# A change to a kernel

A Trainium2 kernel in Tile. Each change is traced through the code before it is run; then its result is given, and at the end why.

## The inputs

From the reference program:

~~~python
D_MODEL = 1024
BATCH = 1
SEQ = 512
DEPTH = 2
CTX_LEN = 256
GRID_W = 64
EPS = 1e-6
F32 = jnp.float32
ATT_HEADS = 8
ATT_KV_HEADS = 2
ATT_GROUP = ATT_HEADS // ATT_KV_HEADS
HEAD_DIM = 64
WINDOW = 128
WBLK = 128
ROPE_BASE = 10000.0
ROPE_AXIS_DIM = HEAD_DIM // 2
ROPE_FREQS = ROPE_AXIS_DIM // 2
GLA_HEADS = 4
GLA_DK = 64
GLA_DV = 128
GLA_RANK = 16
GLA_TAU = 16.0
RET_HEADS = 4
RET_DK = 64
RET_DV = 128
CHUNK = 64
N_BRANCH = 3
BRANCH_W = ATT_HEADS * HEAD_DIM
D_FF = 2816
CONV_W = 3
IN_SIZES = (
    ATT_HEADS * HEAD_DIM, ATT_KV_HEADS * HEAD_DIM, ATT_KV_HEADS * HEAD_DIM,
    GLA_HEADS * GLA_DK, GLA_HEADS * GLA_DK, GLA_HEADS * GLA_DV, GLA_HEADS * GLA_DV,
    2 * GLA_RANK,
    RET_HEADS * RET_DK, RET_HEADS * RET_DK, RET_HEADS * RET_DV, RET_HEADS * RET_DV,
    N_BRANCH * D_MODEL,
)
D_IN = sum(IN_SIZES)
kernel_name = 'hybrid_parallel_mixer_dit'
_drawn_inputs = setup_inputs
def setup_inputs(seed: int = 0) -> dict:
    key = jax.random.key(seed)
    ks = jax.random.split(key, 24)
    D = D_MODEL
    def nrm(k, shape, scale):
        return jax.random.normal(k, shape, F32) * scale
    ret_base = jnp.log(-jnp.log(1.0 - 2.0 ** (-5.0 - jnp.arange(RET_HEADS, dtype=F32))))
    return {
        'x': nrm(ks[0], (BATCH, SEQ, D), 1.0),
        'c': nrm(ks[1], (BATCH, D), 1.0),
        'ctx': nrm(ks[2], (BATCH, CTX_LEN, D), 1.0),
        'c_ctx': nrm(ks[3], (D,), 1.0),
        'ada_w': nrm(ks[4], (DEPTH, D, 6 * D), 0.5 * D ** -0.5),
        'ada_b': nrm(ks[5], (DEPTH, 6 * D), 0.02),
        'norm1_g': 1.0 + nrm(ks[6], (DEPTH, D), 0.05),
        'norm2_g': 1.0 + nrm(ks[7], (DEPTH, D), 0.05),
        'w_in': nrm(ks[8], (DEPTH, D, D_IN), D ** -0.5),
        'attn_q_norm_g': 1.0 + nrm(ks[9], (DEPTH, HEAD_DIM), 0.05),
        'attn_k_norm_g': 1.0 + nrm(ks[10], (DEPTH, HEAD_DIM), 0.05),
        'attn_sink': nrm(ks[11], (DEPTH, ATT_HEADS), 0.5),
        'gla_gate_w': nrm(ks[12], (DEPTH, 2, GLA_RANK, GLA_HEADS * GLA_DK), GLA_RANK ** -0.5),
        'gla_gate_b': nrm(ks[13], (DEPTH, 2, GLA_HEADS * GLA_DK), 0.1),
        'gla_out_norm_g': 1.0 + nrm(ks[14], (DEPTH, GLA_DV), 0.05),
        'ret_log_decay': ret_base[None, None, :] + nrm(ks[15], (DEPTH, 2, RET_HEADS), 0.1),
        'ret_out_norm_g': 1.0 + nrm(ks[16], (DEPTH, RET_DV), 0.05),
        'w_branch': nrm(ks[17], (DEPTH, N_BRANCH, BRANCH_W, D), BRANCH_W ** -0.5),
        'w_out': nrm(ks[18], (DEPTH, D, D), D ** -0.5),
        'ffn_up': nrm(ks[19], (DEPTH, D, 2 * D_FF), D ** -0.5),
        'ffn_conv_w': nrm(ks[20], (DEPTH, CONV_W, 2 * D_FF), CONV_W ** -0.5),
        'ffn_conv_b': nrm(ks[21], (DEPTH, 2 * D_FF), 0.02),
        'ffn_down': nrm(ks[22], (DEPTH, D_FF, D), D_FF ** -0.5),
    }
def setup_inputs(seed=0):
    import zlib
    import numpy as np
    out = dict(_drawn_inputs(seed))
    spreads = {}
    factors = {'attn_q_norm_g': 8.0,
     'attn_k_norm_g': 8.0,
     'attn_sink': 8.0,
     'gla_gate_b': 7.836,
     'gla_out_norm_g': 7.313,
     'ret_out_norm_g': 7.05,
     'ffn_conv_b': 6.754,
     'norm2_g': 2.982}
    for name, (base, spread) in spreads.items():
        noise = np.random.default_rng([zlib.crc32(name.encode()), seed]).standard_normal(out[name].shape)
        drawn = base * np.exp(spread * noise) if base else spread * noise
        out[name] = jnp.asarray(drawn.astype(out[name].dtype))
    for name, factor in factors.items():
        out[name] = (out[name] * factor).astype(out[name].dtype)
    return out
~~~

## The kernel

This version passes the check below. Parts that the changes do not touch are left out, as marked.

~~~python
# ... lines 1 to 4 stand in the diff
from concourse import mybir
F32 = mybir.dt.float32
F32R = mybir.dt.float32r
AF = mybir.ActivationFunctionType
ALU = mybir.AluOpType
AX = mybir.AxisListType
PSUM = bass.MemoryType.PSUM
DRAM = bass.MemoryType.DRAM
L, D, KD = 2, 1024, 8
TL, TC = 512, 256
TA = TL + TC
# ... lines 16 to 19 left out
NEG = -1.0e30
# ... lines 21 to 29 stand in the diff
SML = {}
_n = 0
for _name, _w in [("cc", 16), ("adab", 96), ("n1g", 16), ("n2g", 16), ("qg", 2), ("kg", 2),
# ... lines 33 to 54 left out
    cos, sin = np.cos(ang).astype(f), np.sin(ang).astype(f)
# ... lines 56 to 68 left out
    con = np.concatenate([np.asarray(c[k], f) for k in CON], 1)
    ret = np.concatenate([np.maximum(i - j, 0), np.maximum(j - i, 0),
                          np.broadcast_to(i + 1, (128, 128)), np.broadcast_to(128 - i, (128, 128))], 1)
    return np.ascontiguousarray(con, f), np.ascontiguousarray(ret, f)
def pack(a):
    A = {k: np.asarray(v) for k, v in a.items()}
# ... lines 75 to 77 left out
    def units(w):
        K, N = w.shape
        return w.reshape(K // 128, 128, N // 128, 128).transpose(2, 1, 0, 3)
    def rows(v, n=128):
        return np.broadcast_to(v, (n,) + v.shape).reshape(n, -1)
    r = {}
    r["x0"] = kp(np.concatenate([A["x"][0].T, A["ctx"][0].T], 1))
    con, ret = constants()
# ... lines 86 to 98 left out
    pr = rd.reshape(2, 2, 2, 2)
    s["retb"] = np.concatenate([rows(pr[..., 0], 64), rows(pr[..., 1], 64)], 0)
    s["retc"] = np.concatenate([rows(rd[:, 0], 64), rows(rd[:, 1], 64)], 0)
# ... lines 102 to 108 stand in the diff
    r["win"] = np.stack([units(main[l]) for l in range(L)])
    r["wga"] = np.stack([kp(wi[l, :, g0:g0 + 32]) for l in range(L)])
    gw = np.zeros((2, 33, 512), f)
# ... lines 112 to 118 left out
    r["wo"] = np.stack([units(A["w_out"][l]) for l in range(L)])
    r["up"] = np.stack([units(A["ffn_up"][l]) for l in range(L)])
    r["dn"] = np.stack([units(A["ffn_down"][l]) for l in range(L)])
# ... lines 122 to 128 stand in the diff
def shape(k):
    return SHAPES[k]
U_AQ, U_AK, U_AV, U_GQ, U_GK, U_GV, U_GR = 0, 4, 5, 6, 8, 10, 14
U_RQ, U_RK, U_RV, U_RG, U_MG = 18, 20, 22, 26, 30
SWAP = [(i + 16) % 32 for i in range(32)]
FNEXT = {4: 5, 5: 0, 0: 1, 1: 2, 2: 3}
# ... lines 135 to 140 stand in the diff
        self.dbg = dbg or {}
        P = lambda **k: ctx.enter_context(tc.tile_pool(**k))
        self.cp = P(name="cp", bufs=1)
# ... lines 144 to 156 stand in the diff
        return self.sp.tile(list(shape), dt, name=name or f"slot{k}", tag=f"s{k}")
    def pg(self):
        return self.pp.tile([128, 1024], F32, name="pg", tag="pg", bufs=2)
    def psS(self):
        return self.pp.tile([128, 1024], F32, name="ps", tag="ps", bufs=1)
    def pm(self):
        return self.pp.tile([128, 512], F32, name="pm", tag="pm", bufs=2)
    def c(self, name, a=0, b=None):
        lo, hi = CON[name]
        return self.con[:, lo + a: (hi if b is None else lo + b)]
    def s(self, name, a, b=None):
        lo, _ = SML[name]
        return self.sml[:, lo + a: lo + (a + 1 if b is None else b)]
# ... lines 170 to 172 left out
    def weights(self, src, nk, m=128):
        nc = self.nc
        raw = self.wp.tile([128, 8, 128], F32, name="raw", tag="raw", bufs=2)
        hi = self.wp.tile([128, 8, 128], F32R, name="whi", tag="whi", bufs=2)
        lo = self.wp.tile([128, 8, 128], F32R, name="wlo", tag="wlo", bufs=2)
# ... lines 178 to 183 left out
    def product(self, ps, w, nk, h, cols, m=128):
# ... lines 185 to 190 left out
    def split(self, src, hi, lo, eng=None):
        nc = self.nc
        nc.scalar.activation(out=hi, in_=src, func=AF.Copy)
        (eng or nc.vector).tensor_tensor(out=lo, in0=src, in1=hi.bitcast(F32), op=ALU.subtract)
    def setup(self):
        nc, i = self.nc, self.i
# ... lines 197 to 203 stand in the diff
        self.cs = self.cp.tile([128, 8, 32], F32, name="cs")
# ... lines 205 to 207 left out
        self.mod = [self.cp.tile([128, 48, 2], F32, name=f"mod{l}") for l in range(L)]
        self.nsink = self.cp.tile([128, 16], F32, name="nsink")
        nc.vector.tensor_scalar(out=self.nsink, in0=self.s("sink", 0, 16), scalar1=-1.0, scalar2=None, op0=ALU.mult)
        self.lg = self.cp.tile([128, 32], F32, name="lgam")
# ... lines 212 to 232 stand in the diff
        ps = self.psS()
        for k in range(8):
            sq = self.t3("sq")
# ... lines 236 to 238 left out
                nc.tensor.matmul(ps[32 * g:32 * g + 32, lo:hi], self.c("ones32"), sq[:, lo:hi],
                                 start=(k < 4), stop=(k >= 4))
        part = self.t3("part")
# ... lines 242 to 245 left out
        ssq = self.smp.tile([128, 8], F32, name="ssq", tag="nsm")
        for t in range(nt):
            p = pt if t < 4 else pt2
            nc.tensor.transpose(p[:, (t % 4) * 128:(t % 4) * 128 + 128], part[:, t * 128:t * 128 + 128], self.c("ident"))
# ... lines 250 to 256 left out
        rs = self.smp.tile([128, 8], F32, name="rs", tag="nsm")
        nc.scalar.activation(out=rs[:, 0:nt], in_=ssq[:, 0:nt], func=AF.Sqrt, scale=1.0 / D, bias=self.epsD[:, 0:1])
        nc.vector.reciprocal(out=rs[:, 0:nt], in_=rs[:, 0:nt])
# ... lines 260 to 282 stand in the diff
        ps = self.pg()
        self.product(ps, w, 8, h, cols)
        return ps
    def rope(self, dst, src, eng=None):
        nc = self.nc
        sw = self.t2("sw")
        nc.vector.stream_shuffle(out=sw, in_=src, mask=SWAP)
        t = self.t2("rt")
# ... lines 291 to 304 stand in the diff
        qc = A if nq > 512 else A[:1]
        QS = [self.slot(k, [128, 4, TA], F32R, name=f"QS{k}") for k in range(2)]
        KK = self.slot(2, [128, 2, 2, TA], F32R, name="KK")
        Va = self.cp.tile([128, 6, 128], F32, name="Va", tag="Va", bufs=1)
        ssp = self.psS()
        qsb = []
        for n, u in enumerate([U_AK] + list(range(U_AQ, U_AQ + 4))):
            isk = u == U_AK
# ... lines 313 to 319 stand in the diff
                                    scalar2=None, op0=ALU.mult)
            if isk:
                rk = self.head_rs(l, [sq], hi, 64.0 * EPS, 1.0)
# ... lines 323 to 338 left out
            else:
                n = u - U_AQ
                self.rope(raw[:, 0:TL], raw[:, 0:TL])
                for par in range(2):
                    a, b = 64 * par, 64 * (1 - par)
                    hd = 2 * n + par
                    q = QS[hd // 4][:, hd % 4]
                    nc.scalar.activation(out=q[a:a + 64, 0:hi], in_=raw[a:a + 64, 0:hi], func=AF.Copy)
# ... lines 347 to 358 stand in the diff
        ps = self.psS()
        for u, sq in enumerate(sqs):
            for lo in range(0, ncol, 512):
                hi = min(lo + 512, ncol)
                nc.tensor.matmul(ps[32 * u:32 * u + 32, lo:hi], self.c("hsel"), sq[:, lo:hi], start=True, stop=True)
        part = self.t3("part")
# ... lines 365 to 367 left out
        for t0 in range(0, nt, 4):
# ... lines 369 to 374 left out
            nc.scalar.activation(
                out=rs[:, t0:t0 + m, 0:nu, :],
                in_=p[:, 0:m * w].rearrange("p (t u r) -> p t u r", u=nu, r=32)[:, :, :, 0:2],
# ... lines 378 to 387 stand in the diff
        for t in range(nt):
# ... lines 389 to 393 left out
            W = nb * 128 + 256
            blocks = list(range(k0, k1)) + [4, 5]
            ts = slice(t * 128, t * 128 + 128)
# ... lines 397 to 403 stand in the diff
                    ps = self.psS()
# ... lines 405 to 408 left out
                    S = ps[:, c0:768]
# ... lines 410 to 412 left out
                    else:
                        if t == 3:
                            nc.vector.tensor_tensor(out=ps[:, c0:c0 + 128], in0=ps[:, c0:c0 + 128], in1=self.c("band", 0, 128), op=ALU.add)
                            nc.vector.tensor_reduce(out=m0, in_=S, axis=AX.X, op=ALU.max)
                        else:
                            mk = self.c("band", 0, 640) if t > 0 else self.c("band", 128, 640)
                            nc.vector.tensor_tensor_reduce(out=S, in0=S, in1=mk, op0=ALU.add, op1=ALU.max,
# ... lines 420 to 429 stand in the diff
                nc.scalar.activation(out=st[:, 3, :], in_=st[:, 3, :], func=AF.Exp)
                nc.vector.tensor_tensor(out=st[:, 2, :], in0=st[:, 2, :], in1=st[:, 3, :], op=ALU.add)
                nc.vector.reciprocal(out=st[:, 4, :], in_=st[:, 2, :])
# ... lines 433 to 439 stand in the diff
                        nc.tensor.transpose(pt[:, n * 128:n * 128 + 128], pr[n][:, b * 128:b * 128 + 128], self.c("ident"))
                    T = self.t2("PT")
                    if b % 2:
                        nc.vector.tensor_copy(out=T, in_=pt)
                    else:
                        nc.scalar.activation(out=T, in_=pt, func=AF.Copy)
# ... lines 446 to 455 stand in the diff
        qc = A if nq > 512 else A[:1]
        nqc = qc[-1][1]
        gqk = self.slot(4, [128, 2, 2, TA], name="gqk")
        gv = self.slot(3, [128, 6, 512], name="gv")
        ga = self.cp.tile([33, TA], F32, name="ga", tag="ga", bufs=1)
        w = self.weights(self.i["wga"][l], 8, m=32)
        ps = self.pg()
        self.product(ps, w, 8, h, A, m=32)
        nc.vector.memset(ga[32:33, :], 1.0)
        nc.scalar.activation(out=ga[0:32, :], in_=ps[0:32, 0:TA], func=AF.Copy)
        gw = self.cp.tile([33, 512], F32, name="gw", tag="gd", bufs=1)
        nc.sync.dma_start(out=gw, in_=self.i["gw"][l])
# ... lines 468 to 484 stand in the diff
        og = self.dp.tile([6, 128, 512], F32, name=f"og{l}")
        ssq = self.smp.tile([128, 6, 4], F32, name="gss", tag="oss", bufs=1)
        nc.vector.memset(S[0:64, 4], 0.0)
        nc.vector.memset(S[64:128, 5], 0.0)
        for t in FORDER:
# ... lines 490 to 498 left out
            nc.tensor.matmul(p[:, 0:256], self.c("tsf"), lg[:, t, 0:256], start=True, stop=True)
            nc.tensor.matmul(p[:, 256:512], self.c("tsb"), lg[:, t, 256:512], start=True, stop=True)
# ... lines 501 to 504 left out
                nc.tensor.transpose(pk[:, pa * 128:pa * 128 + 128], gqk[:, 1, pa, ts], self.c("ident"))
# ... lines 506 to 511 left out
            nc.vector.tensor_tensor(
                out=ke.rearrange("p (h d c) -> p h d c", h=4, d=2),
                in0=e.rearrange("p (d h c) -> p h d c", h=4, d=2),
# ... lines 515 to 521 stand in the diff
                nc.vector.scalar_tensor_tensor(out=d, in0=S[64:128, t, hd, :], scalar=E[64:128, t, hd, 1:2], in1=d,
                                               op0=ALU.mult, op1=ALU.add)
        order = FORDER if nq > 512 else FORDER[2:]
        for t in order:
            ts = slice(t * 128, t * 128 + 128)
# ... lines 527 to 530 left out
                    nc.tensor.matmul(p[:, o:o + 128], lg[:, t, o:o + 128], self.c("tcb" if d else "tcf"), start=True, stop=True)
# ... lines 532 to 535 left out
            for src, ee, dst, eng in ((0, ec, qs, nc.vector), (1, en, ks, nc.gpsimd)):
                for d in range(2):
                    for par in range(2):
                        r = slice(64 * par, 64 * par + 64)
                        eng.tensor_tensor(
                            out=dst[64 * d:64 * d + 64].rearrange("p (pa par t) -> p par pa t", pa=2, par=2)[:, par],
# ... lines 542 to 547 stand in the diff
                    r = slice(64 * d, 64 * d + 64)
# ... lines 549 to 551 left out
            for d, dst in ((0, at), (1, ab)):
                nc.vector.scalar_tensor_tensor(
# ... lines 554 to 556 left out
                    op0=ALU.min, op1=ALU.mult)
            nc.gpsimd.tensor_tensor(out=at, in0=at, in1=ab, op=ALU.add)
# ... lines 559 to 566 stand in the diff
        for hd in range(4):
# ... lines 568 to 578 left out
        for hd in range(4):
# ... lines 580 to 585 left out
        sq = self.t2("osq")
        nc.scalar.activation(out=sq, in_=p, func=AF.Square)
        nc.vector.tensor_reduce(out=ssq[:, t, :], in_=sq.rearrange("p (h v) -> p h v", h=4), axis=AX.X, op=ALU.add)
    def ret_cols(self, l, h, nq):
        nc = self.nc
        A = [(0, 512), (512, 768)]
        qc = A if nq > 512 else A[:1]
        nqc = qc[-1][1]
        rqk = self.slot(0, [128, 2, 2, TA], name="rqk")
        rv = self.slot(1, [128, 6, 512], name="rv")
        for n in range(4):
# ... lines 597 to 603 stand in the diff
                ps = self.unit(l, u0 + p, h, cols)
# ... lines 605 to 611 stand in the diff
        nc.sync.dma_start(out=rc[:, 0:512], in_=self.i["rcon"])
        ga = lambda d, hd: self.lg[:, 8 * l + 4 * d + hd:8 * l + 4 * d + hd + 1]
        Dt = self.cp.tile([128, 4, 128], F32, name="Dt", tag="gd", bufs=1)
        qt = self.cp.tile([128, 2, 2, 128], F32, name="qt", tag="qt")
        kt = self.cp.tile([128, 4, 2], F32, name="kt", tag="kt")
        sd = self.cp.tile([128, 4], F32, name="sd", tag="sd")
        tmp = self.t2("dtmp")
        for d, dst in ((0, Dt), (1, tmp.rearrange("p (h t) -> p h t", h=4))):
            for hd in range(4):
                nc.scalar.activation(out=dst[:, hd, :], in_=rc[:, 128 * d:128 * d + 128], func=AF.Exp, scale=ga(d, hd))
            nc.vector.tensor_tensor(out=dst, in0=dst, in1=self.c("mkb" if d else "mkf").unsqueeze(1).to_broadcast([128, 4, 128]), op=ALU.mult)
        nc.vector.tensor_tensor(out=Dt, in0=Dt, in1=tmp.rearrange("p (h t) -> p h t", h=4), op=ALU.add)
        for d in range(2):
            for pa in range(2):
                j = 16 + 4 * l + 2 * d + pa
                nc.scalar.activation(out=qt[:, d, pa, :], in_=rc[:, 256 + 128 * d:384 + 128 * d], func=AF.Exp,
                                     scale=self.lg[:, j:j + 1])
        nc.vector.tensor_tensor(out=kt.rearrange("p h d -> p d h"), in0=self.c("pos").rearrange("p (d h) -> p d h", d=2),
                                in1=self.lg[:, 8 * l:8 * l + 8].rearrange("p (d h) -> p d h", d=2), op=ALU.mult)
# ... lines 631 to 638 stand in the diff
        ssq = self.smp.tile([128, 6, 4], F32, name="rss", tag="rss", bufs=1)
        nc.vector.memset(S[0:64, 4], 0.0)
        nc.vector.memset(S[64:128, 5], 0.0)
        for t in FORDER:
            ts = slice(t * 128, t * 128 + 128)
            pk = self.pm()
            for pa in range(2):
                nc.tensor.transpose(pk[:, pa * 128:pa * 128 + 128], rqk[:, 1, pa, ts], self.c("ident"))
            ke = self.t2("ke")
            nc.vector.tensor_tensor(
                out=ke.rearrange("p (h d c) -> p h d c", h=4, d=2),
# ... lines 650 to 656 stand in the diff
                nc.vector.scalar_tensor_tensor(out=d, in0=S[64:128, t, hd, :], scalar=sd[64:128, hd:hd + 1], in1=d,
                                               op0=ALU.mult, op1=ALU.add)
        order = FORDER if nq > 512 else FORDER[2:]
        for t in order:
            ts = slice(t * 128, t * 128 + 128)
# ... lines 662 to 673 left out
            at = self.t2("at")
            hv = lambda v: v.rearrange("p (pa par t) -> p par pa t", pa=2, par=2)
# ... lines 676 to 696 stand in the diff
        rs = self.smp.tile([128, 6, 4], F32, name="ors", tag="ors", bufs=1)
        nc.scalar.activation(out=rs[:, 0:nt], in_=ssq[:, 0:nt], func=AF.Sqrt, scale=1.0 / 128, bias=self.epsD[:, 0:1])
        nc.vector.reciprocal(out=rs[:, 0:nt], in_=rs[:, 0:nt])
        for t in range(nt):
            ts = slice(t * 128, t * 128 + 128)
            o = self.t2("ol")
            nc.sync.dma_start(out=o, in_=og[t])
            ov = o.rearrange("p (h v) -> p h v", h=4)
            nc.vector.tensor_tensor(out=ov, in0=ov, in1=rs[:, t].unsqueeze(2).to_broadcast([128, 4, 128]), op=ALU.mult)
            p = self.pm()
            for hd in range(4):
                nc.tensor.transpose(p[:, 128 * hd:128 * hd + 128], ov[:, hd, :], self.c("ident"))
            y = self.t2("y")
            for hd in range(4):
# ... lines 711 to 717 stand in the diff
        for d in range(8):
            ps = self.unit(l, U_MG + 8 * z + d, h, cols)
            sg = self.t3("sg")
            nc.scalar.activation(out=sg[:, 0:n], in_=ps[:, 0:n], func=AF.Tanh, scale=0.5)
            w = self.weights(self.i["wbr"][l, z, d], 4)
            ps = self.pg()
            self.product(ps, w, 4, y, cols)
            m = M[d // 4][:, d % 4, 0:n]
            if z == 0:
                nc.vector.scalar_tensor_tensor(out=m, in0=sg[:, 0:n], scalar=1.0, in1=ps[:, 0:n], op0=ALU.add, op1=ALU.mult)
# ... lines 728 to 733 stand in the diff
            nc.vector.scalar_tensor_tensor(out=X(d)[:, lo:hi], in0=ps[:, lo:hi], scalar=gate(d, v), in1=xin[:, lo:hi],
                                           op0=ALU.mult, op1=ALU.add)
    def layer(self, l, x, xd):
        nc = self.nc
        A = [(0, 512), (512, 768)]
        last = l == L - 1
# ... lines 740 to 777 stand in the diff
            w = self.weights(self.i["wo"][l, d], 8)
            ps = self.pg()
            self.product(ps, w, 8, lambda k, part: (mh if part == 0 else ml)[:, k, :], cols)
            xin = self.t3("xin")
# ... lines 782 to 787 stand in the diff
            al = [self.slot(k, [128, 4, TA], F32R, name=f"al{k}") for k in (4, 5)]
            for t in range(t0, t1):
                ab = []
                for half in range(2):
# ... lines 792 to 799 left out
                    for lo, hi in cols:
                        nc.vector.scalar_tensor_tensor(out=acc[:, lo + 1:hi], in0=ps[:, lo:hi - 1], scalar=cw(0),
                                                       in1=acc[:, lo + 1:hi], op0=ALU.mult, op1=ALU.add)
                        nc.vector.scalar_tensor_tensor(out=acc[:, lo:hi - 1], in0=ps[:, lo + 1:hi], scalar=cw(2),
                                                       in1=acc[:, lo:hi - 1], op0=ALU.mult, op1=ALU.add)
                    ab.append(acc)
# ... lines 806 to 811 stand in the diff
                w = self.weights(self.i["dn"][l, d, :, t0 * 128:t1 * 128], ng)
                ps = self.pg()
# ... lines 814 to 824 left out
    def run(self):
# ... lines 826 to 828 left out
# ... lines 829 to 835 stand in the diff
# ... lines 836 to 848 left out
~~~

## The check

Each version is built for the chip and then run in the instruction-level simulator with its race detector on. The run must end, and the outputs must be finite and agree with the reference within bounds. A version can fail by a data race, a semaphore race, a deadlock, NaN or inf, wrong values, a read of memory that it has not written, or a refusal by the build. The simulator fills memory that was never written with NaN and refuses most reads of bytes that still belong to an earlier tile. Tile gives a tile its slot at its first write; tiles of one tag take their slots in the order in which the code first writes them, while other ready work may be reordered; a deadlock over slots is found when the kernel is built.

## Change 1, to the kernel above

~~~diff
--- before.py
+++ after.py
@@ -1,4 +1,5 @@
 from contextlib import ExitStack
+from itertools import chain
 import numpy as np
 import concourse.bass as bass
 import concourse.tile as tile
@@ -21,9 +22,9 @@
 GROUPS = [(0, 8), (8, 15), (15, 22)]
 CON = {}
 _n = 0
-for _name, _w in [("ident", 128), ("tcf", 128), ("tcb", 128), ("tsf", 128), ("tsb", 128),
-                  ("mkf", 128), ("mkb", 128), ("band", 640), ("cos", 512), ("sin", 512),
-                  ("hsf", 2), ("hsb", 2), ("pos", 8), ("ones32", 32), ("hsel", 32), ("sel2", 2)]:
+for _name, _w in [("ident", 128), ("ones32", 32), ("hsel", 32), ("sel2", 2), ("hsf", 2), ("hsb", 2), ("pos", 8),
+                  ("cos", 512), ("sin", 512), ("band", 640), ("tcf", 128), ("tcb", 128), ("tsf", 128),
+                  ("tsb", 128), ("mkf", 128), ("mkb", 128)]:
     CON[_name] = (_n, _n + _w)
     _n += _w
 NCON = _n
@@ -102,7 +103,10 @@
     s["cw"] = A["ffn_conv_w"].reshape(2, 3, 44, 128).transpose(3, 0, 2, 1).reshape(128, 264)
     s["cb"] = A["ffn_conv_b"].reshape(2, 44, 128).transpose(2, 0, 1).reshape(128, 88)
     r["sml"] = np.concatenate([s[k] for k in SML], 1)
-    r["ada"] = np.stack([units(A["ada_w"][l]) for l in range(L)])
+    r["ada"] = units(A["ada_w"][0][:, :2048])
+    adt = A["ada_w"].transpose(0, 2, 1).reshape(2, 48, 128, 2, 512)
+    r["adv"] = adt.transpose(0, 3, 1, 2, 4)
+    r["crow"] = rows(np.stack([A["c"][0], A["c_ctx"]]).reshape(2, 2, 512).transpose(1, 0, 2))
     wi = A["w_in"]
     g0 = 512 + 128 + 128 + 256 + 256 + 512 + 512
     main = np.concatenate([wi[:, :, :g0], wi[:, :, g0 + 32:]], 2)
@@ -122,7 +126,7 @@
     return {k: np.ascontiguousarray(v.reshape(shape(k))) for k, v in r.items()}
 SHAPES = {
     "x0": (128, KD * TA), "con": (128, NCON), "rcon": (128, 512), "sml": (128, NSML),
-    "ada": (L, 48, 128, 1024), "win": (L, 54, 128, 1024), "wga": (L, 128, 256), "gw": (L, 33, 512),
+    "ada": (16, 128, 1024), "adv": (L, 2, 48, 128, 512), "crow": (128, 2048), "win": (L, 54, 128, 1024), "wga": (L, 128, 256), "gw": (L, 33, 512),
     "wbr": (L, 3, 8, 128, 512), "wo": (L, 8, 128, 1024), "up": (L, 44, 128, 1024),
     "dn": (L, 8, 128, NFF * 128),
 }
@@ -135,6 +139,25 @@
 BNEXT = {5: 4, 4: 3, 3: 2, 2: 1, 1: 0}
 FORDER = [4, 5, 0, 1, 2, 3]
 BORDER = [5, 4, 3, 2, 1, 0]
+def mingle(a, b, n, drain=True):
+    for c in a:
+        yield c
+        for _ in range(n):
+            c = next(b, None)
+            if c is None:
+                break
+            yield c
+    if drain:
+        yield from b
+def weave(main, side=iter(()), rate=0.0, drain=True):
+    due = 0.0
+    for c in main:
+        due += rate * c
+        while due >= 1.0:
+            next(side, None)
+            due -= 1.0
+    for _ in side if drain else ():
+        pass
 class Prog:
     def __init__(self, tc, ctx, ins, out, dbg=None):
         self.tc, self.nc, self.i, self.out = tc, tc.nc, ins, out
@@ -144,13 +167,15 @@
         self.hp = P(name="hp", bufs=1)
         self.wp = P(name="wp", bufs=2)
         self.sp = P(name="sp", bufs=1)
-        self.t3p = P(name="t3p", bufs=8)
+        self.t3p = P(name="t3p", bufs=4)
         self.t2p = P(name="t2p", bufs=6)
         self.smp = P(name="smp", bufs=2)
         self.pp = P(name="pp", bufs=2, space=PSUM)
         self.dp = P(name="dp", bufs=1, space=DRAM)
     def t3(self, name, n=TA, dt=F32):
         return self.t3p.tile([128, n], dt, name=name, tag="t3")
+    def tP(self, name):
+        return self.t3p.tile([128, TA], F32, name=name, tag="P")
     def t2(self, name, shape=(128, 512), dt=F32):
         return self.t2p.tile(list(shape), dt, name=name, tag="t2")
     def slot(self, k, shape, dt=F32, name=None):
@@ -197,7 +222,9 @@
         self.con = self.cp.tile([128, NCON], F32, name="con")
         self.sml = self.cp.tile([128, NSML], F32, name="sml")
         nc.scalar.dma_start(out=self.sml, in_=i["sml"])
-        nc.scalar.dma_start(out=self.con, in_=i["con"])
+        n1 = CON["cos"][0]
+        nc.scalar.dma_start(out=self.con[:, 0:n1], in_=i["con"][:, 0:n1])
+        self.con_rest = lambda: nc.scalar.dma_start(out=self.con[:, n1:], in_=i["con"][:, n1:])
         self.epsD = self.cp.tile([128, 2], F32, name="eps")
         nc.vector.memset(self.epsD[:, 0:1], EPS)
         nc.vector.memset(self.epsD[:, 1:2], 64.0 * EPS)
@@ -212,21 +239,47 @@
         a, b = SML["reta"][0], SML["retc"][1]
         nc.scalar.activation(out=self.lg, in_=self.sml[:, a:b], func=AF.Exp)
         nc.vector.tensor_scalar(out=self.lg, in0=self.lg, scalar1=-1.0, scalar2=None, op0=ALU.mult)
-    def ada(self, l, tiles):
-        nc = self.nc
-        for t in tiles:
-            raw = self.wp.tile([128, 8, 128], F32, name="ra", tag="raw", bufs=2)
-            nc.sync.dma_start(out=raw.rearrange("p a b -> p (a b)"), in_=self.i["ada"][l, t])
-            ps = self.pm()
+    def ada(self, l, tiles, raws=None):
+        nc = self.nc
+        for n, t in enumerate(tiles):
+            if raws and n < len(raws):
+                raw = raws[n]
+            else:
+                raw = self.wp.tile([128, 8, 128], F32, name="ra", tag="raw", bufs=2)
+                nc.sync.dma_start(out=raw.rearrange("p a b -> p (a b)"), in_=self.i["ada"][t])
+            ps = self.pg()
             for k in range(8):
                 g = k % 4
                 nc.tensor.matmul(ps[32 * g:32 * g + 32, 0:128], self.cs[:, k, :], raw[:, k, :],
                                  start=(k < 4), stop=(k >= 4))
             sb = self.smp.tile([128, 128], F32, name="adsb", tag="adsb", bufs=1)
             nc.vector.tensor_copy(out=sb, in_=ps[:, 0:128])
-            nc.tensor.matmul(ps[:, 256:258], sb, self.c("sel2"), start=True, stop=True)
-            nc.vector.tensor_scalar(out=self.mod[l][:, t, :], in0=ps[:, 256:258],
+            nc.tensor.matmul(ps[:, 512:514], sb, self.c("sel2"), start=True, stop=True)
+            nc.vector.tensor_scalar(out=self.mod[l][:, t, :], in0=ps[:, 512:514],
                                     scalar1=self.s("adab", 48 * l + t), scalar2=None, op0=ALU.add)
+            yield 1.0
+    def ada_rows(self, l, jobs):
+        nc = self.nc
+        junk = self.t2("junk")
+        for hf in range(2):
+            cr = []
+            for v in range(2):
+                t = self.t2("crow")
+                nc.sync.dma_start(out=t, in_=self.i["crow"][:, 1024 * hf + 512 * v:1024 * hf + 512 * v + 512])
+                nc.scalar.activation(out=t, in_=t, func=AF.Silu)
+                cr.append(t)
+            for t, nv in jobs:
+                raw = self.t2("adr")
+                nc.sync.dma_start(out=raw, in_=self.i["adv"][l, hf, t])
+                for v in range(nv):
+                    m = self.mod[l][:, t, v:v + 1]
+                    acc = self.smp.tile([128, 1], F32, name="aacc", tag="aacc") if hf else m
+                    nc.vector.scalar_tensor_tensor(out=junk, in0=raw, scalar=1.0, in1=cr[v], op0=ALU.mult, op1=ALU.mult,
+                                                   accum_out=acc)
+                    if hf:
+                        nc.vector.scalar_tensor_tensor(out=m, in0=m, scalar=self.s("adab", 48 * l + t), in1=acc,
+                                                       op0=ALU.add, op1=ALU.add)
+                yield 1.0
     def norm(self, x, gname, l, sh0, sc0, ncol):
         nc = self.nc
         segs = [(0, 512)] + ([(512, ncol)] if ncol > 512 else [])
@@ -260,23 +313,21 @@
         pb = self.psS()
         for t in range(nt):
             nc.tensor.transpose(pb[:, t * 128:t * 128 + 128], rs[:, t:t + 1].to_broadcast([128, 128]), self.c("ident"))
-        rb = self.t3("rb")
-        nc.scalar.activation(out=rb[:, 0:ncol], in_=pb[:, 0:ncol], func=AF.Copy)
         A = self.smp.tile([128, 8, 2], F32, name="A", tag="A")
         nv = len(segs)
-        nc.vector.scalar_tensor_tensor(
-            out=A, in0=self.mod[l][:, sc0:sc0 + 8, :], scalar=1.0,
-            in1=self.s(gname, 8 * l, 8 * l + 8).unsqueeze(2).to_broadcast([128, 8, 2]),
-            op0=ALU.add, op1=ALU.mult)
         hh = self.hp.tile([128, 8, TA], F32R, name="hh", tag="hh")
         hl = self.hp.tile([128, 8, TA], F32R, name="hl", tag="hl")
         for k in range(8):
             h = self.t3("h")
-            nc.vector.tensor_tensor(out=h[:, 0:ncol], in0=x(k), in1=rb[:, 0:ncol], op=ALU.mult)
+            nc.vector.tensor_scalar(out=A[:, k, 0:len(segs)], in0=self.mod[l][:, sc0 + k, 0:len(segs)], scalar1=1.0,
+                                    scalar2=self.s(gname, 8 * l + k), op0=ALU.add, op1=ALU.mult)
             for v, (lo, hi) in enumerate(segs):
-                nc.vector.tensor_scalar(out=h[:, lo:hi], in0=h[:, lo:hi], scalar1=A[:, k, v:v + 1],
-                                        scalar2=self.mod[l][:, sh0 + k, v:v + 1], op0=ALU.mult, op1=ALU.add)
-            self.split(h[:, 0:ncol], hh[:, k, 0:ncol], hl[:, k, 0:ncol])
+                nc.vector.scalar_tensor_tensor(out=h[:, lo:hi], in0=x(k)[:, lo:hi], scalar=A[:, k, v:v + 1],
+                                               in1=pb[:, lo:hi], op0=ALU.mult, op1=ALU.mult)
+                sh = self.mod[l][:, sh0 + k, v:v + 1]
+                nc.scalar.activation(out=hh[:, k, lo:hi], in_=h[:, lo:hi], func=AF.Identity, bias=sh)
+                nc.vector.scalar_tensor_tensor(out=hl[:, k, lo:hi], in0=h[:, lo:hi], scalar=sh,
+                                               in1=hh[:, k, lo:hi].bitcast(F32), op0=ALU.add, op1=ALU.subtract)
         return lambda k, part: (hh if part == 0 else hl)[:, k, :]
     def unit(self, l, u, h, cols):
         w = self.weights(self.i["win"][l, u], 8)
@@ -291,14 +342,12 @@
         nc.vector.tensor_tensor(out=t, in0=src, in1=self.c("cos"), op=ALU.mult)
         nc.gpsimd.tensor_tensor(out=sw, in0=sw, in1=self.c("sin"), op=ALU.mult)
         nc.vector.tensor_tensor(out=dst, in0=t, in1=sw, op=ALU.add)
-    def to_tokens(self, dst, src, tiles):
-        nc = self.nc
-        for g in range(0, len(tiles), 4):
-            ts = tiles[g:g + 4]
-            p = self.pm()
-            for n, t in enumerate(ts):
-                nc.tensor.transpose(p[:, n * 128:n * 128 + 128], src[:, t * 128:t * 128 + 128], self.c("ident"))
-            nc.scalar.activation(out=dst(ts), in_=p[:, 0:len(ts) * 128].rearrange("p (t c) -> p t c", c=128), func=AF.Copy)
+    def to_tokens(self, dst, src):
+        nc = self.nc
+        p = self.pg()
+        for t in range(6):
+            nc.tensor.transpose(p[:, t * 128:t * 128 + 128], src[:, t * 128:t * 128 + 128], self.c("ident"))
+        nc.scalar.activation(out=dst, in_=p[:, 0:TA].rearrange("p (t c) -> p t c", c=128), func=AF.Copy)
     def att_cols(self, l, h, nq):
         nc = self.nc
         A = [(0, 512), (512, 768)]
@@ -313,7 +362,7 @@
             cols = A if isk else qc
             hi = cols[-1][1]
             ps = self.unit(l, u, h, cols)
-            sq = self.t3("sq")
+            sq = self.tP("sq")
             nc.scalar.activation(out=sq[:, 0:hi], in_=ps[:, 0:hi], func=AF.Square)
             raw = self.t3("qraw")
             nc.vector.tensor_scalar(out=raw[:, 0:hi], in0=ps[:, 0:hi], scalar1=self.s("kg" if isk else "qg", l),
@@ -347,12 +396,14 @@
                     nc.vector.tensor_tensor(out=q[b:b + 64, 0:hi], in0=raw[a:a + 64, 0:hi],
                                             in1=q[a:a + 64, 0:hi].bitcast(F32), op=ALU.subtract)
                 qsb.append(sq)
+            yield 7.0
         rq = self.head_rs(l, qsb, qc[-1][1], EPS, 1.0 / 64)
         ps = self.unit(l, U_AV, h, A)
         v = self.t3("v")
         nc.scalar.activation(out=v, in_=ps[:, 0:TA], func=AF.Copy)
-        self.to_tokens(lambda ts: Va[:, ts[0]:ts[-1] + 1, :], v, list(range(6)))
-        return QS, KK, Va, rq
+        self.to_tokens(Va, v)
+        self.att = QS, KK, Va, rq
+        yield 7.0
     def head_rs(self, l, sqs, ncol, eps, scale):
         nc = self.nc
         nt, nu = ncol // 128, len(sqs)
@@ -378,10 +429,11 @@
                 func=AF.Sqrt, scale=scale, bias=b)
         nc.vector.reciprocal(out=rs[:, 0:nt, 0:nu, :], in_=rs[:, 0:nt, 0:nu, :])
         return rs
-    def att_mix(self, l, QS, KK, Va, rq, nq):
-        nc = self.nc
+    def att_mix(self, l, nq):
+        nc = self.nc
+        QS, KK, Va, rq = self.att
         nt = nq // 128
-        oa = self.dp.tile([128, 4, TA], F32, name=f"oa{l}")
+        oa = self.oa = self.dp.tile([128, 4, TA], F32, name=f"oa{l}")
         nrq = self.smp.tile([128, 6, 8], F32, name="nrq", tag="nrq", bufs=1)
         nc.vector.tensor_scalar(out=nrq[:, 0:nt], in0=rq.rearrange("p t u r -> p t (u r)")[:, 0:nt], scalar1=-1.0, scalar2=None, op0=ALU.mult)
         rqv = rq.rearrange("p t u r -> p t (u r)")
@@ -397,7 +449,11 @@
             for sg in range(2):
                 heads = [2 * sg, 2 * sg + 1, 4 + 2 * sg, 5 + 2 * sg]
                 st = self.smp.tile([128, 5, 4], F32, name="st", tag="st")
-                pr = []
+                if sg:
+                    pr = [self.tP("P") for _ in range(4)]
+                else:
+                    p4 = self.slot(5, [128, 4, TA], name="P4")
+                    pr = [p4[:, n, :] for n in range(4)]
                 for n, hd in enumerate(heads):
                     kv = hd // 4
                     q = QS[kv][:, hd % 4, ts]
@@ -420,10 +476,9 @@
                                                            scale=1.0, scalar=-BIG, accum_out=m0)
                     nc.vector.tensor_scalar(out=st[:, 1, n:n + 1], in0=m0, scalar1=nrq[:, t, hd:hd + 1],
                                             scalar2=self.nsink[:, 8 * l + hd:8 * l + hd + 1], op0=ALU.mult, op1=ALU.min)
-                    p = self.t3("P")
-                    nc.scalar.activation(out=p[:, 0:W], in_=S, func=AF.Exp, scale=rqv[:, t, hd:hd + 1],
+                    nc.scalar.activation(out=pr[n][:, 0:W], in_=S, func=AF.Exp, scale=rqv[:, t, hd:hd + 1],
                                          bias=st[:, 1, n:n + 1], accum_out=st[:, 2, n:n + 1])
-                    pr.append(p)
+                    yield
                 for g in range(2):
                     nc.vector.tensor_tensor(out=st[:, 3, 2 * g:2 * g + 2], in0=st[:, 1, 2 * g:2 * g + 2],
                                             in1=self.s("sink", 8 * l + heads[2 * g], 8 * l + heads[2 * g] + 2), op=ALU.add)
@@ -433,7 +488,8 @@
                 for n in range(4):
                     nc.vector.tensor_scalar(out=pr[n][:, 0:W], in0=pr[n][:, 0:W], scalar1=st[:, 4, n:n + 1],
                                             scalar2=None, op0=ALU.mult)
-                po = self.psS()
+                po = self.pm()
+                yield
                 for b, kb in enumerate(blocks):
                     pt = self.pm()
                     for n in range(4):
@@ -446,10 +502,10 @@
                     for kv in range(2):
                         nc.tensor.matmul(po[64 * kv:64 * kv + 64, 0:256], Va[:, kb, 64 * kv:64 * kv + 64],
                                          T[:, 256 * kv:256 * kv + 256], start=(b == 0), stop=(b == len(blocks) - 1))
+                    yield
                 o = self.smp.tile([128, 256], F32, name="osb", tag="osb", bufs=1)
                 nc.scalar.activation(out=o, in_=po[:, 0:256], func=AF.Copy)
                 nc.sync.dma_start(out=oa[:, 2 * sg:2 * sg + 2, ts], in_=o.rearrange("p (g q) -> p g q", q=128))
-        return oa
     def gla_cols(self, l, h, nq):
         nc = self.nc
         A = [(0, 512), (512, 768)]
@@ -468,17 +524,21 @@
         for p in range(2):
             ps = self.unit(l, U_GK + p, h, A)
             nc.scalar.activation(out=gqk[:, 1, p, :], in_=ps[:, 0:TA], func=AF.Copy)
+            yield 7.0
         for n in range(4):
             ps = self.unit(l, U_GV + n, h, A)
             v = self.t3("v")
             nc.scalar.activation(out=v, in_=ps[:, 0:TA], func=AF.Copy)
-            self.to_tokens(lambda ts: gv[:, ts[0]:ts[-1] + 1, n * 128:n * 128 + 128], v, list(range(6)))
+            self.to_tokens(gv[:, :, n * 128:n * 128 + 128], v)
+            yield 7.0
         for p in range(2):
             ps = self.unit(l, U_GQ + p, h, qc)
             nc.scalar.activation(out=gqk[:, 0, p, 0:nqc], in_=ps[:, 0:nqc], func=AF.Copy, scale=0.125)
-        return gqk, gv, ga, gw
-    def gla_mix(self, l, gqk, gv, ga, gw, nq):
-        nc = self.nc
+            yield 7.0
+        self.gla = gqk, gv, ga, gw
+    def gla_mix(self, l, nq):
+        nc = self.nc
+        gqk, gv, ga, gw = self.gla
         lg = self.slot(5, [128, 6, 512], name="lg")
         S = self.slot(2, [128, 6, 4, 128], name="Sg")
         E = self.smp.tile([128, 6, 4, 2], F32, name="E", tag="E", bufs=1)
@@ -515,7 +575,9 @@
                 in1=pk[:, 0:256].rearrange("p (h c) -> p h c", h=4).unsqueeze(2).to_broadcast([128, 4, 2, 64]),
                 op=ALU.mult)
             nc.scalar.activation(out=E[:, t], in_=pk[:, 256:264].rearrange("p (h e) -> p h e", h=4), func=AF.Exp)
+            yield
             self.states(S, t, ke, gv, lambda hd: E[0:64, t, hd, 1:2])
+            yield
         for t in BORDER[1:-1]:
             for hd in range(4):
                 d = S[64:128, BNEXT[t], hd, :]
@@ -542,6 +604,7 @@
                             in0=gqk[r, src, :, ts],
                             in1=ee[r].rearrange("p (d pa t) -> p d pa t", d=2, pa=2)[:, d],
                             op=ALU.mult)
+            yield
             ps = self.psS()
             for d in range(2):
                 for hd in range(4):
@@ -559,8 +622,10 @@
             sc = self.t2("sc")
             nc.gpsimd.tensor_tensor(out=sc.rearrange("p (h v) -> p h v", h=4), in0=S[:, t],
                                     in1=E[:, t, :, 0:1].to_broadcast([128, 4, 128]), op=ALU.mult)
+            yield
             self.out_tile(t, at, qs, sc, gv, og, ssq)
-        return og, ssq
+            yield
+        self.gout = og, ssq
     def states(self, S, t, ke, v, dec):
         nc = self.nc
         p = self.pm()
@@ -597,7 +662,8 @@
             ps = self.unit(l, U_RV + n, h, A)
             v = self.t3("v")
             nc.scalar.activation(out=v, in_=ps[:, 0:TA], func=AF.Copy)
-            self.to_tokens(lambda ts: rv[:, ts[0]:ts[-1] + 1, n * 128:n * 128 + 128], v, list(range(6)))
+            self.to_tokens(rv[:, :, n * 128:n * 128 + 128], v)
+            yield 7.0
         for which, u0, cols, sc in ((1, U_RK, A, 0.125), (0, U_RQ, qc, 1.0)):
             for p in range(2):
                 n = cols[-1][1]
@@ -605,7 +671,8 @@
                 dst = rqk[:, which, p, :]
                 nc.scalar.activation(out=dst[:, 0:n], in_=ps[:, 0:n], func=AF.Copy, scale=sc)
                 self.rope(dst[:, 0:TL], dst[:, 0:TL])
-        return rqk, rv
+                yield 7.0
+        self.ret = rqk, rv
     def ret_tables(self, l):
         nc = self.nc
         rc = self.t3("rc")
@@ -631,8 +698,9 @@
         nc.scalar.activation(out=kt, in_=kt, func=AF.Exp)
         nc.scalar.activation(out=sd, in_=self.lg[:, 24 + 4 * l:28 + 4 * l], func=AF.Exp, scale=128.0)
         return Dt, qt, kt, sd
-    def ret_mix(self, l, rqk, rv, tab, nq):
-        nc = self.nc
+    def ret_mix(self, l, tab, nq):
+        nc = self.nc
+        rqk, rv = self.ret
         Dt, qt, kt, sd = tab
         S = self.slot(3, [128, 6, 4, 128], name="Sr")
         orr = self.dp.tile([6, 128, 512], F32, name=f"or{l}")
@@ -650,7 +718,9 @@
                 in0=kt.unsqueeze(3).to_broadcast([128, 4, 2, 64]),
                 in1=pk[:, 0:256].rearrange("p (h c) -> p h c", h=4).unsqueeze(2).to_broadcast([128, 4, 2, 64]),
                 op=ALU.mult)
+            yield
             self.states(S, t, ke, rv, lambda hd: sd[0:64, hd:hd + 1])
+            yield
         for t in BORDER[1:-1]:
             for hd in range(4):
                 d = S[64:128, BNEXT[t], hd, :]
@@ -676,21 +746,25 @@
             nc.vector.tensor_tensor(
                 out=hv(at), in0=p.rearrange("p (par pa t) -> p par pa t", par=2, pa=4)[:, :, 0:2],
                 in1=hv(Dt.rearrange("p h t -> p (h t)")), op=ALU.mult)
+            yield
             self.out_tile(t, at, qs, S[:, t].rearrange("p h v -> p (h v)"), rv, orr, ssq)
-        return orr, ssq
+            yield
+        self.rout = orr, ssq
     def gates(self, l, u0, gname, h, cols):
         nc = self.nc
         n = cols[-1][1]
-        G = []
+        G = self.G = []
         for hd in range(4):
             ps = self.unit(l, u0 + hd, h, cols)
-            g = self.t3("G")
+            g = self.tP("G")
             nc.scalar.activation(out=g[:, 0:n], in_=ps[:, 0:n], func=AF.Silu)
             nc.vector.tensor_scalar(out=g[:, 0:n], in0=g[:, 0:n], scalar1=self.s(gname, l), scalar2=None, op0=ALU.mult)
             G.append(g)
-        return G
-    def finish(self, l, og, ssq, G, nq, slots):
-        nc = self.nc
+            yield n / 98.0
+    def finish(self, l, out, nq, slots):
+        nc = self.nc
+        og, ssq = out
+        G = self.G
         nt = nq // 128
         yh = self.slot(slots[0], [128, 4, TA], F32R, name="yh")
         yl = self.slot(slots[1], [128, 4, TA], F32R, name="yl")
@@ -711,7 +785,8 @@
                 nc.vector.tensor_tensor(out=y[:, 128 * hd:128 * hd + 128], in0=p[:, 128 * hd:128 * hd + 128],
                                         in1=G[hd][:, ts], op=ALU.mult)
             self.split(y.rearrange("p (h t) -> p h t", h=4), yh[:, :, ts], yl[:, :, ts])
-        return lambda k, part: (yh if part == 0 else yl)[:, k, :]
+            yield
+        self.y = lambda k, part: (yh if part == 0 else yl)[:, k, :]
     def branch(self, l, z, h, y, M, cols):
         nc = self.nc
         n = cols[-1][1]
@@ -728,6 +803,7 @@
             else:
                 nc.vector.scalar_tensor_tensor(out=sg[:, 0:n], in0=sg[:, 0:n], scalar=1.0, in1=ps[:, 0:n], op0=ALU.add, op1=ALU.mult)
                 nc.gpsimd.tensor_tensor(out=m, in0=m, in1=sg[:, 0:n], op=ALU.add)
+            yield n / 65.0
     def residual(self, X, d, xin, ps, gate, segs):
         nc = self.nc
         for v, (lo, hi) in enumerate(segs):
@@ -740,38 +816,34 @@
         nq = TL if last else TA
         cols = A[:1] if last else A
         h = self.norm(x, "n1g", l, 0, 8, TA)
-        QS, KK, Va, rq = self.att_cols(l, h, nq)
-        oa = self.att_mix(l, QS, KK, Va, rq, nq)
-        gqk, gv, ga, gw = self.gla_cols(l, h, nq)
-        og, gss = self.gla_mix(l, gqk, gv, ga, gw, nq)
+        big = l == 0
+        weave(self.att_cols(l, h, nq))
+        weave(self.gla_cols(l, h, nq), self.att_mix(l, nq), 1.6 if big else 1.2)
+        weave(self.ret_cols(l, h, nq), self.gla_mix(l, nq), 0.55 if big else 0.5)
         tab = self.ret_tables(l)
-        rqk, rv = self.ret_cols(l, h, nq)
-        orr, rss = self.ret_mix(l, rqk, rv, tab, nq)
-        G = self.gates(l, U_GR, "gng", h, cols)
-        if l == 0:
-            self.ada(0, range(16, 48))
+        weave(self.gates(l, U_GR, "gng", h, cols), self.ret_mix(l, tab, nq), 0.9)
         M = [self.slot(k, [128, 4, TA], name=f"M{k}") for k in (2, 4)]
         oh = self.slot(5, [128, 4, TA], F32R, name="oh")
         ol = self.slot(0, [128, 4, TA], F32R, name="ol")
         for k in range(4):
             o = self.t3("oin")
-            nc.sync.dma_start(out=o[:, 0:nq], in_=oa[:, k, 0:nq])
+            nc.sync.dma_start(out=o[:, 0:nq], in_=self.oa[:, k, 0:nq])
             self.split(o[:, 0:nq], oh[:, k, 0:nq], ol[:, k, 0:nq])
-        self.branch(l, 0, h, lambda k, part: (oh if part == 0 else ol)[:, k, :], M, cols)
-        y = self.finish(l, og, gss, G, nq, (1, 3))
-        G = self.gates(l, U_RG, "rng", h, cols)
-        self.branch(l, 1, h, y, M, cols)
-        y = self.finish(l, orr, rss, G, nq, (0, 5))
-        self.branch(l, 2, h, y, M, cols)
-        if l == 0:
-            self.ada(1, range(48))
+        weave(self.branch(l, 0, h, lambda k, part: (oh if part == 0 else ol)[:, k, :], M, cols),
+              self.finish(l, self.gout, nq, (1, 3)), 0.1)
+        fill = self.ada_rows(0, [(t, 2) for t in range(16, 48)]) if big else iter(())
+        y = self.y
+        weave(self.gates(l, U_RG, "rng", h, cols))
+        weave(mingle(self.branch(l, 1, h, y, M, cols), fill, 4, False), self.finish(l, self.rout, nq, (0, 5)), 0.1)
+        weave(mingle(self.branch(l, 2, h, self.y, M, cols), fill, 4))
         mh = self.hp.tile([128, 8, TA], F32R, name="mh", tag="hh")
         ml = self.hp.tile([128, 8, TA], F32R, name="ml", tag="hl")
         for k in range(8):
             self.split(M[k // 4][:, k % 4, 0:nq], mh[:, k, 0:nq], ml[:, k, 0:nq])
         mod = self.mod[l]
         g1 = self.smp.tile([128, 8, 2], F32, name="g1", tag="g1")
-        nc.vector.tensor_scalar(out=g1, in0=mod[:, 16:24, :], scalar1=0.5, scalar2=None, op0=ALU.mult)
+        nv = len(cols)
+        nc.vector.tensor_scalar(out=g1[:, :, 0:nv], in0=mod[:, 16:24, 0:nv], scalar1=0.5, scalar2=None, op0=ALU.mult)
         Xs = [self.slot(k, [128, 4, TA], name=f"X{k}") for k in (1, 3)]
         X = lambda k: Xs[k // 4][:, k % 4, :]
         for d in range(8):
@@ -782,6 +854,7 @@
             nc.sync.dma_start(out=xin[:, 0:nq], in_=xd[:, d, 0:nq])
             self.residual(X, d, xin, ps, lambda d, v: g1[:, d, v:v + 1], cols)
         h2 = self.norm(lambda k: X(k)[:, 0:nq], "n2g", l, 24, 32, nq)
+        fill = self.ada_rows(1, [(t, 2 if t < 16 else 1) for t in range(48)]) if l == 0 else iter(())
         for g, (t0, t1) in enumerate(GROUPS):
             ng = t1 - t0
             ah = [self.slot(k, [128, 4, TA], F32R, name=f"ah{k}") for k in (0, 2)]
@@ -806,6 +879,8 @@
                 a, b = ab
                 nc.scalar.activation(out=a[:, 0:nq], in_=a[:, 0:nq], func=AF.Silu)
                 nc.vector.tensor_tensor(out=a[:, 0:nq], in0=a[:, 0:nq], in1=b[:, 0:nq], op=ALU.mult)
+                for _ in range(5):
+                    next(fill, None)
                 k = t - t0
                 self.split(a[:, 0:nq], ah[k // 4][:, k % 4, 0:nq], al[k // 4][:, k % 4, 0:nq])
             for d in range(8):
@@ -829,7 +904,15 @@
         Xs = [self.slot(k, [128, 4, TA], name=f"X{k}") for k in (1, 3)]
         for s in range(2):
             nc.sync.dma_start(out=Xs[s], in_=x0[:, 4 * s:4 * s + 4, :])
-        self.ada(0, [t for k in range(8) for t in (8 + k, k)])
+        first = [t for k in range(8) for t in (8 + k, k)]
+        raws = []
+        for n, k in enumerate((0, 2, 4, 5)):
+            big = self.slot(k, [128, 3, 8, 128], name="aw")
+            for j in range(3):
+                nc.sync.dma_start(out=big[:, j].rearrange("p k c -> p (k c)"), in_=self.i["ada"][first[3 * n + j]])
+                raws.append(big[:, j])
+        self.con_rest()
+        weave(self.ada(0, first, raws))
         x, xd = (lambda k: Xs[k // 4][:, k % 4, :]), x0
         for l in range(L):
             x, xd = self.layer(l, x, xd)
~~~

### Trace

1. The diff in order.
   - `chain` import.
   - `CON` reorder.
   - `ada` cut to 16 units; `adv` and `crow` inputs added.
   - `mingle` and `weave`.
   - `t3p` goes from 8 to 4 buffers, plus tag "P".
   - `con` loaded by two DMAs.
   - `ada` becomes a generator on `pg` columns 0:128 and 512:514. `ada_rows` is new, on t2 and "aacc".
   - `norm` reads `pb` in PSUM directly.
   - `to_tokens` uses one `pg`.
   - `sq`, `P` and `G` move to `tP`; P4 goes in slot 5; `po` moves from `psS` to `pm`.
   - Stages yield and pass results on `self`.
   - `layer` interleaves them, `g1` is narrowed, and FFN tiles advance `fill`.
   - `run` preloads 12 ada units into slots 0, 2, 4, 5.

2. Constants. Does any name move away from its data? `constants()` concatenates `c[k] for k in CON`, so data follows the table. The first part is 128+32+32+2+2+2+8 = 206 columns, ending at cos. It holds ident, ones32, hsel, sel2, hsf, hsb and pos. `ada` needs only `sel2`, and `con_rest()` stands before the first `weave` in `run`. Both halves are written before layer 0.

3. First ada. `units` of a 1024×2048 matrix gives (16,128,8,128), matching `(16,128,1024)`. `first` is 8,0,9,1,…,15,7. Slots give n=0..11, as `3*n+j` runs 0..11; trips 12..15 use tag raw. Each `big` is 3·8·128 = 3072 words, equal to 4·768, so the slots do not grow. X sits in slots 1 and 3, untouched. The product goes to bank 0 of `pg`; k=0..3 starts quadrants 0..3 and k=4..7 adds there. The sel2 product goes to column 512, the second bank, two fp32 columns. It cannot clear bits in the first bank.

4. `ada_rows` layout. `transpose(0,2,1)` gives (2,6144,1024), reshaped to [l,t,p,hf,c], then (l,hf,t,p,c). `adv[l,hf,t]` is [128,512] with output channel on partitions. `crow` is [hf,v,c], at 1024·hf+512·v, inside 2048. For t=16, v=0, hf=0 the accumulator is written into `m`; at hf=1 `m = (m + adab) + acc`. Both halves and the bias are counted once. `m` is written before it is read. The accumulator is taken as the sum along the row; the printed code has no other use of it on `scalar_tensor_tensor`, so a small doubt stays.

5. Does `fill` finish in time? Layer 0: 32 jobs × 2 halves = 64 yields. Branch 1 yields 8 times with 4 each, 32; branch 2 takes the other 32 and `mingle` drains past the last yield. `g1` follows. Layer 1's fill has 96 yields; 22 FFN tiles × 5 = 110 calls, so the last `mod` write precedes layer 1's norm. For t≥16 only v=0 is written. Layer 1 `g1` reads `0:nv` with nv=1, and norm2 has one segment. The last residual's gate lines are left out; the printed `residual` asks only for v in its segments.

6. t2 slots. `ada_rows` holds junk and two crow tiles across yields: 3 of 6. A raw is released before its yield. `finish(rout)` adds `o` and `y`: 5 at a yield-free stretch. At hf=1 the old crow tiles have had their last read, and raw is free, so two new ones fit. In `gla_mix` qs, ks or qs, at, sc may be held at a yield; `rope` adds sw and rt: at most 5. No tile waits on a later release.

7. "P" and t3 slots. `att_cols`: K's sq is consumed by `head_rs` before four q squares fill "P", and those are consumed by the second `head_rs`. `att_mix` with sg=1 takes four, freed at the transposes; sg=0 uses slot 5. Four G are held until `finish(gout)` drains, then `gates(U_RG)` takes four. Printed t3 users hold one or two (raw, v, sg, a/b accumulators, sq with part). Four suffices for the printed ones.

8. `po` on `pm`, bufs=2: does a held `po` starve `pt`? First writes go pt0, po, pt1, …; pt0 is released after T is copied, pt1 takes that slot, and every later pt the same, while po keeps the other. Strict rotation would block pt2, but the passing code's `norm` held `rb` across eight `h` tiles of one eight-buffer tag, the eighth `h` being first written by an instruction that reads `rb`, so slots come from whichever is free. In the weave `gla_cols` uses only `pg`, since `to_tokens` moved there. Nothing else claims `pm` while `po` is open.

9. `po` accumulation: kv 0 writes partitions 0-63 and kv 1 64-127, each with start at b=0. Per the Trainium skill's PSUM page a clear reaches the bank over written quadrants only, so the two groups keep apart, and the pt transposes are in another bank.

10. Shared slots under weaving.
    - Att holds 0,1,2 and P4 in 5; `gla_cols` takes 4,3.
    - `gla_mix` takes 5,2 after att drains; `ret_cols` takes 0,1.
    - `ret_mix` takes 3 after gv's last read. M takes 2,4.
    - oh/ol take 5,0. `finish` takes 1,3 beside branch 0, which reads 5,0; then 0,5 beside branch 1, which reads 1,3.

    No two live together.

11. Late binding. `self.att`, `self.gla`, `self.ret` are each set before the side generator's first `next`. `self.G` is read at the first `next` of `finish`: gout's finish drains before `gates(U_RG)` rebinds it. `y = self.y` is taken before the second finish resets it; branch 2 receives `self.y` after that drain. `ret_tables` reuses tag gd only after `gla_mix` drains its `gw`.

12. `norm`. `A[:, k, 0:nv]` is (1+scale)·g, with a [128,1] `s(...)`. `h = x·A·pb` has one PSUM input, columns 0:512 and 512:768, one bank each. ScalarE gives h+shift into hh; VectorE computes (h+shift)−hh. Same mathematics. The one `psS` buffer is held to the loop's end and no other `psS` is asked for meanwhile.

13. `to_tokens`: six transposes fill 768 columns, each within one bank (4 then 2); the destinations are [128,6,128]. In `states`, `out_tile` and branch, data passes only through tiles, so Tile orders it. SBUF growth is the small "aacc" alone; t3p still has eight 3072-byte buffers.

14. No fault follows. The riskiest new access is `po` held in a two-buffer `pm`; it closes with `to_tokens` taking `self.pg()` and pt released after each copy to T. Residual doubts are the accumulator's meaning and left-out lines using t3. The forecast is a pass.

Verdict before the run: it passes the check (chance of passing: 84 in 100).

### Result

The version passed the check.

## Why change 1 passed

A near version deadlocked:

~~~text
DeadlockException: Deadlock detected!
Tile ga_12972 (needed by I-13028, InstMemset from kernel.py::494) is waiting for a slot of tag 'ga' (without tag= or offset=, a tile's tag is its name) of pool 'cp' (bufs=1); all of that tag's slots are held by ga_1041.
Tile kt_12949 (needed by I-12967, InstTensorTensor from kernel.py::670) is waiting for a slot of tag 'kt' (without tag= or offset=, a tile's tag is its name) of pool 'cp' (bufs=1); all of that tag's slots are held by kt_1018.
[cut]
~~~

From that version to this one (the hunks that bear on the fault; 14 others are left out):

~~~diff
--- before.py
+++ after.py
@@ -792,11 +818,8 @@
         h = self.norm(x, "n1g", l, 0, 8, TA)
         big = l == 0
-        fill = self.ada(0, range(16, 48)) if big else iter(())
-        weave(self.att_cols(l, h, nq), fill, 0.15, False)
+        weave(self.att_cols(l, h, nq))
+        weave(self.gla_cols(l, h, nq), self.att_mix(l, nq), 1.6 if big else 1.2)
+        weave(self.ret_cols(l, h, nq), self.gla_mix(l, nq), 0.55 if big else 0.5)
         tab = self.ret_tables(l)
-        if big:
-            fill = chain(fill, self.ada(1, range(48)))
-        weave(mingle(self.gla_cols(l, h, nq), fill, 8), self.att_mix(l, nq), 0.8 if big else 1.2)
-        weave(self.ret_cols(l, h, nq), self.gla_mix(l, nq), 0.55 if big else 0.5)
         weave(self.gates(l, U_GR, "gng", h, cols), self.ret_mix(l, tab, nq), 0.9)
         M = [self.slot(k, [128, 4, TA], name=f"M{k}") for k in (2, 4)]
~~~

The most fragile place is tag "gd", shared under `bufs=1` by `gw` in `gla_cols` and `Dt` in `ret_tables`. `Dt` is read until `ret_mix` ends, and `gw` is handed on to `gla_mix`.

In this version `tab = self.ret_tables(l)` stands after the weaves that drain `gla_cols` and `gla_mix`. `gw` is therefore finished before `Dt` is first written, and `Dt` is released by `ret_mix`. The kernel before the change had the same order.

The near version ran `ret_tables` before the weave of `gla_cols`. `Dt` took the slot, `gw` waited for it, `gla_mix` waited for `gw`, and `ret_mix`, which alone frees `Dt`, stood behind work that needs `gla_mix`. One such chain is slot 3: `Sr` needs it and `gv` holds it.

The message fits. `kt_1018` precedes `ga_1041`, and `kt_12949` precedes `ga_12972`, the order of tables before `gla_cols`. The layer 1 tiles wait on layer 0 tiles that were never released. The "gd" pair is likely in the cut part, since the printed lines do not name it.

The rule comes from the task's Tile facts and the message: tiles of one tag are first written in code order, and a later one waits for a slot to be released. The deadlock arose while building, so nothing reached a chip. The simulator pass settles nothing about one.

The trace in hindsight. The forecast was right. Step 11 decided it in one clause: "`ret_tables` reuses tag gd only after `gla_mix` drains its `gw`". Step 14 ranked `po` as the riskiest access instead, although the near run shows the call order to be the fragile point.

Recounted: 206 columns before cos, 64 and 96 fill yields, 110 calls, 5 of 6 t2 slots.

Step 7 rested partly on left-out t3 users, and step 11 on left-out reads of `gw`. Step 4 left the accumulator's meaning open; the pass settles it for this check, and settles the step 7 doubt as to slots.

To carry over. When stages are reordered or woven in Tile, list every `bufs=1` tag that two stages share, and check that the first holder's last reader is emitted, and can finish, before the second tile's first write.
